# A change to a kernel

A Trainium2 kernel in raw Bass for eight cores. Each change is traced through the code before it is run; then its result is given, and at the end why.

## The inputs

From the reference program:

~~~python
D_MODEL = 1024
BATCH = 8
SEQ = 2048
DEPTH = 1
DEC_BATCH = 128
DEC_SEQ = 4
PAST_LEN = 16384
PAGE_SIZE = 128
N_META = 16
MIX_W = D_MODEL
POOL_W = MIX_W // 2
CONV_W = MIX_W - POOL_W
POOL_WINDOWS = (2, 4, 8, 16)
N_POOL_GROUPS = len(POOL_WINDOWS)
POOL_GC = POOL_W // N_POOL_GROUPS
POOL_BUF = max(POOL_WINDOWS) - 1
CONV_K = 3
D_FF = 2816
EPS = 1e-6
kernel_name = "hybrid_pool_shortconv_convffn_step"
def setup_inputs(seed: int = 0) -> dict:
    key = jax.random.key(seed)
    ks = jax.random.split(key, 20)
    n = jax.random.normal
    f32 = jnp.float32
    return {
        "x_prompt": n(ks[0], (BATCH, SEQ, D_MODEL), f32),
        "x_sample": n(ks[1], (DEC_BATCH, DEC_SEQ, D_MODEL), f32),
        "state_pool": n(ks[2], (DEPTH, DEC_BATCH, POOL_BUF, POOL_W), f32),
        "state_conv": n(ks[3], (DEPTH, DEC_BATCH, CONV_K - 1, CONV_W), f32),
        "state_ffn": n(ks[4], (DEPTH, DEC_BATCH, CONV_K - 1, 2 * D_FF), f32),
        "meta_tokens": n(ks[5], (N_META, D_MODEL), f32),
        "norm_mix": 1.0 + 0.05 * n(ks[6], (DEPTH, D_MODEL), f32),
        "w_in": n(ks[7], (DEPTH, D_MODEL, POOL_W + 3 * CONV_W), f32) * D_MODEL ** -0.5,
        "w_pool": n(ks[8], (DEPTH, N_POOL_GROUPS, POOL_GC, POOL_GC), f32) * POOL_GC ** -0.5,
        "pool_scale": 1.0 + 0.1 * n(ks[9], (DEPTH, POOL_W), f32),
        "conv_w": n(ks[10], (DEPTH, CONV_K, CONV_W), f32) * CONV_K ** -0.5,
        "w_out": n(ks[11], (DEPTH, MIX_W, D_MODEL), f32) * MIX_W ** -0.5,
        "norm_ffn": 1.0 + 0.05 * n(ks[12], (DEPTH, D_MODEL), f32),
        "w_up": n(ks[13], (DEPTH, D_MODEL, 2 * D_FF), f32) * D_MODEL ** -0.5,
        "ffn_conv_w": n(ks[14], (DEPTH, CONV_K, 2 * D_FF), f32) * CONV_K ** -0.5,
        "ffn_conv_b": 0.02 * n(ks[15], (DEPTH, 2 * D_FF), f32),
        "w_down": n(ks[16], (DEPTH, D_FF, D_MODEL), f32) * D_FF ** -0.5,
        "norm_final": 1.0 + 0.05 * n(ks[17], (D_MODEL,), f32),
    }
~~~

## The kernel

This version passes the check below. Parts that the changes do not touch are left out, as marked.

~~~python
from contextlib import ExitStack
import numpy as np
import concourse.bass as bass
import concourse.mybir as mybir
from concourse.bass_utils import run_bass_kernel_spmd
F32 = mybir.dt.float32
BF16 = mybir.dt.bfloat16
AF = mybir.ActivationFunctionType
ALU = mybir.AluOpType
D = 1024
NCORES = 8
SEQ = 2048
NMETA = 16
NSEQ = 16
DSEQ = 4
NPAD = 4
SOFF = NMETA + NPAD
NSM = SOFF + NSEQ * DSEQ
NQ = NSM // 4
DFF = 2816
NFF = 22
EPS = 1e-6
NST = 4
TW = 512
WINDOWS = (2, 4, 8, 16)
NSLOT = 8 + NFF
# ... lines 27 to 29 left out
NW = 4
NX = 5
C_G1, C_G2, C_PS, C_CW, C_FW, C_FB, NCST = 0, 8, 16, 20, 32, 164, 208
ENGS = ("pe", "act", "dve", "pool", "sp")
SAME_ENG_DIST = 1 << 30
class Op:
    __slots__ = ("eng", "fn", "deps", "dsem", "idx", "pos", "sig", "signal")
    def __init__(self, eng, fn, deps, dsem, idx):
        self.eng = eng
        self.fn = fn
        self.deps = deps
        self.dsem = dsem
        self.idx = idx
        self.pos = None
        self.sig = None
        self.signal = False
class Prog:
    def __init__(self):
        self.ops = []
        self.last_writer = {}
        self.readers = {}
    def op(self, eng, fn, reads=(), writes=(), dsem=None):
        deps = set()
        for k in reads:
            w = self.last_writer.get(k)
            if w is not None:
                deps.add(w)
        for k in writes:
            w = self.last_writer.get(k)
            if w is not None:
                deps.add(w)
            deps.update(self.readers.get(k, ()))
        idx = len(self.ops)
        self.ops.append(Op(eng, fn, deps, dsem, idx))
        for k in reads:
            self.readers.setdefault(k, []).append(idx)
        for k in writes:
            self.last_writer[k] = idx
            self.readers[k] = []
        return idx
    def emit(self, nc, final_wait_ops=()):
# ... lines 71 to 75 left out
        for o in ops:
            for d in o.deps:
# ... lines 78 to 80 left out
                elif p.eng != o.eng:
                    p.signal = True
                elif o.eng != "pe" and o.pos - p.pos <= SAME_ENG_DIST:
                    p.signal = True
        for d in final_wait_ops:
# ... lines 86 to 98 left out
        with ExitStack() as es:
            sems = {}
            for k in ["E_" + e for e in ENGS] + dsems:
                sems[k] = es.enter_context(nc.semaphore(k))
            block = es.enter_context(nc.Block())
            def run_stream(ename, eng):
                waited = {}
                for o in streams[ename]:
                    need = {}
                    for d in o.deps:
                        p = ops[d]
                        if p.sig is None:
                            continue
                        if p.dsem is None and p.eng == o.eng and (o.eng == "pe" or o.pos - p.pos > SAME_ENG_DIST):
                            continue
                        s, v = p.sig
# ... lines 115 to 121 left out
                    if o.sig is not None:
                        ins.then_inc(sems[o.sig[0]], 16 if o.dsem is not None else 1)
                if ename == "sp":
                    for d in final_wait_ops:
                        s, v = ops[d].sig
# ... lines 127 to 130 left out
            def _(e):
                run_stream("pe", e)
            @block.scalar
            def _(e):
                run_stream("act", e)
            @block.vector
            def _(e):
                run_stream("dve", e)
            @block.gpsimd
            def _(e):
                run_stream("pool", e)
            @block.sync
            def _(e):
                run_stream("sp", e)
def build_nc():
    nc = bass.Bass("TRN2", target_bir_lowering=False)
    def din(name, shape):
        return nc.dram_tensor(name, shape, F32, kind="ExternalInput").ap()
    def dout(name, shape):
        return nc.dram_tensor(name, shape, F32, kind="ExternalOutput").ap()
# ... lines 151 to 155 left out
    w_pool = din("w_pool", [128, 512])
    cst = din("cst", [128, NCST])
    gfin = din("gfin", [128, D])
    st_pool = din("st_pool", [128, 4 * NSEQ * 15])
# ... lines 160 to 169 left out
    P = Prog()
    finals = []
    with ExitStack() as es:
        def sb(name, shape, dt=F32):
            return es.enter_context(nc.sbuf_tensor(name, shape, dt))
        def psum(name, shape, dt=F32):
            return es.enter_context(nc.psum_tensor(name, shape, dt))
# ... lines 177 to 179 left out
        w_pool_sb = sb("w_pool_sb", [128, 4, 128], BF16)
        cst_sb = sb("cst_sb", [128, NCST])
        gfin_sb = sb("gfin_sb", [128, D])
        ident = sb("ident", [128, 128], BF16)
# ... lines 184 to 188 left out
        hbuf = [sb(f"hbuf{i}", [128, D], BF16) for i in range(3)]
        hT = sb("hT", [128, 8, TW], BF16)
        aT = sb("aT", [128, 8, TW], BF16)
        actT = sb("actT", [128, NFF, TW], BF16)
        sm_arena = sb("sm_arena", [128, 8 * D])
# ... lines 194 to 211 left out
        def sm_keys(lo, hi):
            out = []
            for a, b, ks in sm_parts:
                if a < hi and b > lo:
                    out += [k for k in ks if k not in out]
            return out
# ... lines 218 to 244 left out
        ARENA = 5 * 1028
        arena = sb("arena", [128, ARENA])
        off = 0
        def carve(n):
            nonlocal off
            v = arena[:, off:off + n]
            off += n
            return v
        U = [carve(527) for _ in range(2)]
        AB = [carve(527) for _ in range(2)]
        GC = [carve(512)]
        CV = [carve(514) for _ in range(2)]
        TT = [carve(512) for _ in range(2)]
# ... lines 258 to 263 left out
        G = [psum(f"G{i}", [128, TW]) for i in range(6)]
        TR = [psum(f"TR{i}", [128, 8, 128], BF16) for i in range(2)]
        TRF = [TR[i][:].rearrange("p a b -> p (a b)").bitcast(F32) for i in range(2)]
        NG = len(G)
# ... lines 268 to 272 left out
        def galloc(nref=1):
            assert gfree, "out of PSUM banks (program-order allocation)"
            i = gfree.pop(0)
            gref[i] = nref
            return i
        def gdone(i):
            gref[i] -= 1
            assert gref[i] >= 0
            if gref[i] == 0:
                gfree.append(i)
        def gk(g):
            return ("G", g)
        def gt(g):
            return ("Gt", g)
        def sub(g, k):
            return G[g][:, k * NSM:(k + 1) * NSM]
        S1T = ["arS1_dve", "arS1_pe", "arS1_pool"]
        S3T = ["arS3_act", "arS3_pool"]
        def cc(col):
            return cst_sb[:, col:col + 1]
        wslot += [sm_arena[:, r * D:(r + 1) * D].bitcast(BF16).rearrange("p (a b) -> p a b", b=256) for r in range(1, 8)]
        alias_keys = {NW + r - 1: sm_keys(r * D, (r + 1) * D) for r in range(1, 8)}
        alias_keys_x = sm_keys(0, D)
        x1 = [x1b[:, i, :] for i in range(4)] + [sm_arena[:, 0:D]]
        x1_first = [True]
        def xr_of(s, i):
            return (4 * s + i) % NX
        def load_x1(s, i):
            r = xr_of(s, i)
            r0 = (s * 4 + i) * 128
            extra = []
            if r == NX - 1 and x1_first[0]:
                x1_first[0] = False
                extra = alias_keys_x
            P.op("sp", lambda e: e.dma_start(out=x1[r], in_=xp[r0:r0 + 128, :]),
                 writes=[("x1", r)] + extra, dsem=f"D_x1_{r}")
        load_x1(0, 0)
        P.op("sp", lambda e: e.dma_start(out=cst_sb[:], in_=cst[:, :]), writes=["cst"], dsem="D_cst")
        for i in range(1, 4):
            load_x1(0, i)
        P.op("sp", lambda e: e.dma_start(out=xs_sb[0:NSM, :], in_=xsm[:, :]), writes=["xs"], dsem="D_xs")
        def load_states_s1():
            P.op("sp", lambda e: e.dma_start(out=stc_sb.rearrange("p a b c -> p (a b c)"), in_=st_conv[:, :]),
                 writes=[("stc", j) for j in range(4)], dsem="D_stc")
            P.op("sp", lambda e: e.dma_start(out=stp_sb.rearrange("p a b c -> p (a b c)"), in_=st_pool[:, :]),
                 reads=[("W", 1)], writes=[("stp", j) for j in range(4)], dsem="D_stp")
        def load_states_s3():
            P.op("sp", lambda e: e.dma_start(out=stf_sb.rearrange("p a b c -> p (a b c)"), in_=st_ffn[:, :]),
                 reads=[("aT", 5, 0)], writes=[("stf", c) for c in range(44)], dsem="D_stf")
        def load_gfin():
            P.op("sp", lambda e: e.dma_start(out=gfin_sb[:], in_=gfin[:, :]), writes=["gfin", ("smscr", 1), ("Um", 2), ("UsN", 2), ("UsH", 2)], dsem="D_gfin")
        def mk_consts(e):
            for g, w in enumerate(WINDOWS):
# ... lines 326 to 336 left out
        def mk_ident():
            t = gfin_sb[:, 0:128]
            P.op("pool", lambda e: e.memset(t, 0.0), writes=["gfin"])
            P.op("pool", lambda e: e.affine_select(out=t, in_=t, pattern=[[-1, 128]], compare_op=ALU.not_equal, fill=1.0,
                                                   base=0, channel_multiplier=1), reads=["gfin"], writes=["gfin"])
            P.op("pool", lambda e: e.tensor_copy(out=ident[:], in_=t), reads=["gfin"], writes=["ident"])
        wplan = [t for _ in range(NST) for t in range(NSLOT)]
        resident = []
        def res_dma(dst, src, key, name):
            resident.append((dst, src, key, name))
        for q in range(4):
            res_dma(w_out_sb[:, 2 * q:2 * q + 2, :].rearrange("p a b -> p (a b)"),
# ... lines 349 to 352 left out
        RES_AFTER = {3: (0, 1), 5: (2,), 7: (3,), 11: (4, 5, 6, 7, 8, 9, 10), 16: (11,), 20: (12,), 25: (13,),
                     29: (14,)}
        W_AFTER_X = {0: 0, 1: 2}
# ... lines 356 to 364 left out
        def pump(upto=None):
            while plan:
                kind, i = plan[-1]
                if upto is not None and kind == "w" and i >= upto:
                    return
                if kind == "r":
                    plan.pop()
                    dst, src, key, name = resident[i]
                    P.op("pool", lambda e, dst=dst, src=src: e.dma_start(out=dst, in_=src), writes=key, dsem=name)
                    continue
                if not free_slots:
                    return
                plan.pop()
                slot = free_slots.pop(0)
                slot_of[i] = slot
                extra = []
                if slot >= NW and slot not in alias_done:
                    alias_done.add(slot)
                    extra = alias_keys[slot]
                t = wplan[i]
                P.op("pool", lambda e, slot=slot, t=t: e.dma_start(
                    out=wslot[slot].rearrange("p a b -> p (a b)"), in_=w_str[t, :, :]),
                    reads=[("x1", W_AFTER_X[i])] if i in W_AFTER_X else [], writes=[("W", slot)] + extra, dsem=f"D_w{slot}")
        wuse = [0]
        def next_weights():
            wi = wuse[0]
            wuse[0] += 1
            return slot_of[wi]
        def release(slot):
            free_slots.append(slot)
            pump()
        def norm_stats(src, nrows, junk, junkkey, srckeys, power=False):
            n = nctr[0]
            nctr[0] += 1
            P.op("act", lambda e: e.activation(out=junk, in_=src, func=AF.Square, accum_out=ss_all[0:nrows, n:n + 1]),
                 reads=srckeys, writes=[("ss", n), junkkey])
            if power:
                P.op("pool", lambda e: e.tensor_scalar(out=rs_all[0:nrows, n:n + 1], in0=ss_all[0:nrows, n:n + 1],
                                                       scalar1=1.0 / D, scalar2=EPS, op0=ALU.mult, op1=ALU.add),
                     reads=[("ss", n)], writes=[("rs", n)])
                P.op("pool", lambda e: e.tensor_tensor(out=rs_all[0:nrows, n:n + 1], in0=rs_all[0:nrows, n:n + 1],
                                                       in1=mhalf[0:nrows, :], op=ALU.pow),
                     reads=[("rs", n), "mhalf"], writes=[("rs", n)])
                return n
            P.op("act", lambda e: e.activation(out=rs_all[0:nrows, n:n + 1], in_=ss_all[0:nrows, n:n + 1], func=AF.Sqrt,
                                               scale=1.0 / D, bias=epst[0:nrows, :]),
                 reads=[("ss", n), "epst"], writes=[("rs", n)])
            return n
        def norm_recip(n, nrows):
            P.op("dve", lambda e: e.reciprocal(out=rs_all[0:nrows, n:n + 1], in_=rs_all[0:nrows, n:n + 1]),
                 reads=[("rs", n)], writes=[("rs", n)])
        class Steps:
            def __init__(self, *fns):
                self.fns = list(fns)
            def step(self):
                self.fns.pop(0)()
            def __call__(self):
                while self.fns:
                    self.step()
        def norm_transpose(src, nrows, srckeys, hb, hk, dstT, col0, gcol, dstkeys, power=False):
            hbv = hb[0:nrows, :]
            n = norm_stats(src, nrows, hbv, hk, srckeys, power)
            def scale():
                if power:
                    P.op("dve", lambda e: e.tensor_scalar(out=hbv, in0=src, scalar1=rs_all[0:nrows, n:n + 1],
                                                          scalar2=None, op0=ALU.mult),
                         reads=list(srckeys) + [("rs", n)], writes=[hk])
                    return
                norm_recip(n, nrows)
                P.op("dve", lambda e: e.tensor_scalar(out=hbv, in0=src, scalar1=rs_all[0:nrows, n:n + 1], scalar2=None,
                                                      op0=ALU.mult),
                     reads=list(srckeys) + [("rs", n)], writes=[hk])
            def turn():
                tr = TR[trctr[0] % 2]
                trk = ("TR", trctr[0] % 2)
                trctr[0] += 1
                def do_tr(e):
                    for k in range(8):
                        ins = e.transpose(out=tr[:, k, 0:nrows], in_=hb[0:nrows, k * 128:(k + 1) * 128],
                                          identity=ident[0:nrows, 0:nrows])
                    return ins
                P.op("pe", do_tr, reads=[hk, "ident"], writes=[trk])
                P.op("dve", lambda e: e.tensor_tensor(
                    out=dstT[:, :, col0:col0 + nrows], in0=tr[:, :, 0:nrows],
                    in1=cst_sb[:, gcol:gcol + 8].unsqueeze(2).to_broadcast([128, 8, nrows]), op=ALU.mult),
                    reads=[trk, "cst"], writes=dstkeys)
                if hk in HKI:
                    hfree.append(HKI[hk])
            return Steps(scale, turn)
        def v3(ap, b=4):
            return ap.rearrange("p (a b) -> p a b", b=b)
        hfree = [0, 1, 2]
        HKI = {("hb", i): i for i in range(3)}
        def next_hb(keep=True):
            i = hfree.pop(0)
            if not keep:
                hfree.append(i)
            return hbuf[i], ("hb", i)
        def load_xrot(s, i):
            b = 4 * s + i
            P.op("sp", lambda e: e.dma_start(out=xrot[b % 2][:], in_=xp[b * 128:b * 128 + 128, :]),
                 writes=[("xrot", b % 2)], dsem=f"D_xrot{b % 2}")
        def norm1_block(s, i, power=False):
            if s == 0:
                src, sk = x1[i], ("x1", i)
            else:
                b = 4 * s + i
                src, sk = xrot[b % 2][:], ("xrot", b % 2)
            hb, hk = next_hb()
            return norm_transpose(src, 128, [sk], hb, hk, hT, i * 128, C_G1, [("hT", i)], power)
        def mm_feat(slot, half, rhsT, rhs_keys, ncols, out_ap, g, nk=8, c0=0):
            def f(e):
                for k in range(nk):
                    ins = e.matmul(out_ap, lhsT=wslot[slot][:, k, half * 128:(half + 1) * 128],
                                   rhs=rhsT[:, k, c0:c0 + ncols], start=(k == 0), stop=(k == nk - 1))
                return ins
            P.op("pe", f, reads=[("W", slot)] + rhs_keys, writes=[g] if isinstance(g, tuple) else [gk(g), gt(g)])
        S1_PAIRS = S1_PAIRS_G
        POST_RANK = {("u", False): 0, ("u", True): 0, ("gb", True): 1, ("v", True): 2, ("gc", True): 3, ("gc", False): 1,
                     ("gb", False): 2}
        U_AT = ({3: (1, 1, 4), 2: (2, 2, 5), 1: (4, 4, 8), 0: (7, 7, 8)}, {3: (0,), 2: (1,), 1: (4,), 0: (7,)})
        def stage1(s, mid=None):
            small = (s == 0)
            hkeys = [("hT", i) for i in range(4)]
            slots = {}
            hold = []
            head = {}
            if small:
                for pi in range(2):
                    head[pi] = (next_weights(), [galloc(), galloc()])
                slot, gg = head[0]
                for c0 in (0, 256):
                    for half in range(2):
                        mm_feat(slot, half, hT, [("hT", c0 // 128), ("hT", c0 // 128 + 1)], 256,
                                G[gg[half]][:, c0:c0 + 256], gg[half], c0=c0)
                mid()
                slot, gg = head[1]
                for half in range(2):
                    mm_feat(slot, half, hT, hkeys, TW, G[gg[half]][:, :], gg[half])
            for pi, pair in enumerate(S1_PAIRS):
                if pi in head:
                    slot, gg = head[pi]
                    gsm = galloc(2)
                else:
                    slot = next_weights()
                    gsm = galloc(2) if small else None
                if pi not in head:
                    gg = [galloc(), galloc()]
                    for half in range(2):
                        mm_feat(slot, half, hT, hkeys, TW, G[gg[half]][:, :], gg[half])
                for half, (kind, j) in enumerate(pair):
                    slots[(kind, j)] = (gg[half], gsm, half)
                if small:
                    for half in range(2):
                        mm_feat(slot, half, hTs, ["hTs"], NSM, sub(gsm, half), gsm)
                release(slot)
                for half, (kind, j) in sorted(enumerate(pair), key=lambda t: POST_RANK[t[1][0], "v" in (pair[0][0], pair[1][0])]):
                    g = slots[(kind, j)][0]
                    if kind == "u":
                        main_u_out(j, g)
# ... lines 525 to 539 left out
                    elif kind == "gb":
                        bj = j % 2
                        P.op("dve", lambda e, g=g, j=j, bj=bj: e.tensor_tensor(
                            out=aT[:, 4 + j, :], in0=G[g][:, :], in1=TT[bj], op=ALU.mult),
                            reads=[gk(g), ("TT", bj)], writes=[("aT", 4 + j, i) for i in range(4)] + [gt(g), "arS1_dve"])
                        gdone(g)
                        if small:
                            P.op("dve", lambda e, gsm=gsm, half=half, j=j, bj=bj: e.tensor_tensor(
                                out=v3(aTs[:, 4 + j, :]), in0=v3(sub(gsm, half)), in1=Tcs[bj][:], op=ALU.mult),
                                reads=[gk(gsm), ("Tcs", bj)], writes=[("aTs", 4 + j), gt(gsm)])
                            gdone(gsm)
                if small and pi == 1:
                    scale_wpool()
                if small and pi in (4, 5):
                    fold(2 * pi - 8)
                    fold(2 * pi - 7)
# ... lines 556 to 558 left out
        def small_u(j, gsm, half):
            W = WINDOWS[j]
# ... lines 561 to 571 left out
            def rest():
# ... lines 573 to 582 left out
                    def f(e, cur_m=cur_m, cur_s=cur_s, dst_m=dst_m, dst_s=dst_s, m=m, lo=lo):
                        e.tensor_tensor(out=dst_m[:, lo:31], in0=cur_m[:, lo:31], in1=cur_m[:, lo - m:31 - m], op=ALU.add)
                        return e.tensor_tensor(out=dst_s[:, :, lo:19], in0=cur_s[:, :, lo:19],
                                               in1=cur_s[:, :, lo - m:19 - m], op=ALU.add)
# ... lines 587 to 590 left out
                P.op("pool", lambda e, cur_m=cur_m: e.tensor_tensor(out=cur_m[:, 15:31], in0=cur_m[:, 15:31],
                                                                  in1=invcnt[:, j, :], op=ALU.mult),
                     reads=[("smscr", sc), "invcnt"], writes=[("smscr", sc)])
                def comb(e, cur_m=cur_m, cur_s=cur_s):
                    e.tensor_tensor(out=aTs[:, j, 0:16], in0=cur_m[:, 15:31], in1=um[:, 15:31], op=ALU.subtract)
                    return e.scalar_tensor_tensor(out=v3(aTs[:, j, SOFF:NSM]), in0=cur_s[:, :, 15:19], scalar=1.0 / W,
                                                  in1=us[:, :, 15:19], op0=ALU.mult, op1=ALU.subtract)
                def comb_op():
                    P.op("dve", comb, reads=[("smscr", sc), ("Um", b), ("UsN", b), "invcnt"],
                         writes=[("smscr", sc), ("aTs", j)])
                return comb_op
            return rest
        def main_u_out(j, g):
            b = j % 2
            u = U[b]
            P.op("act", lambda e: e.activation(out=u[:, 15:527], in_=G[g][:, :], func=AF.Copy),
                 reads=[gk(g)] + S3T, writes=[("UN", b), gt(g)])
            gdone(g)
        def main_u(s, j, g):
            W = WINDOWS[j]
# ... lines 611 to 616 left out
            def sums():
# ... lines 618 to 620 left out
                while m < W:
                    lo = 15 - (W - 2 * m)
                    dst = AB[si % 2]
                    P.op("dve", lambda e, cur=cur, dst=dst, m=m, lo=lo: e.tensor_tensor(
                        out=dst[:, lo:527], in0=cur[:, lo:527], in1=cur[:, lo - m:527 - m], op=ALU.add),
                        reads=[("UH", b), ("UN", b), "AB"] + S3T, writes=["AB", "arS1_dve"])
                    cur = dst
                    m *= 2
                    si += 1
                P.op("dve", lambda e, cur=cur: e.scalar_tensor_tensor(
                    out=aT[:, j, :], in0=cur[:, 15:527], scalar=1.0 / W, in1=u[:, 15:527], op0=ALU.mult, op1=ALU.subtract),
                    reads=["AB", ("UN", b)] + S3T, writes=[("aT", j, i) for i in range(4)] + ["arS1_dve"])
            return sums
        def gc_out(g, gsm, half):
            P.op("act", lambda e: e.activation(out=GC[0], in_=G[g][:, :], func=AF.Copy),
                 reads=[gk(g)] + S3T, writes=["GC", gt(g)])
            gdone(g)
            if gsm is not None:
                P.op("act", lambda e: e.activation(out=GCs[:, :], in_=sub(gsm, half), func=AF.Copy),
                     reads=[gk(gsm)], writes=["GCs", gt(gsm)])
                gdone(gsm)
        def small_cv(j, g_v, h_v):
# ... lines 643 to 645 left out
            v_ap = sub(g_v, h_v)
            P.op("dve", lambda e: e.tensor_tensor(out=x[:, :, 2:6], in0=v3(v_ap), in1=v3(GCs[:, :]), op=ALU.mult),
                 reads=[gk(g_v), "GCs"], writes=[("XcvN", b), gt(g_v)])
            gdone(g_v)
            P.op("act", lambda e: e.activation(out=CVsave[:, j, :], in_=x[:, 3, 4:6], func=AF.Copy),
                 reads=[("XcvN", b)], writes=[("CVsave", j)])
            def rest():
                def hist(e):
                    e.tensor_copy(out=x[:, 1:5, 0:2], in_=x[:, 0:4, 4:6])
                    return e.tensor_copy(out=x[:, 5:NQ, 0:2], in_=stc_sb[:, j, :, :])
# ... lines 656 to 658 left out
                P.op("dve", lambda e: e.tensor_scalar(out=t[:], in0=x[:, :, 0:4], scalar1=cc(C_CW + 3 * j), scalar2=None,
                                                      op0=ALU.mult),
                     reads=[("XcvN", b), ("XcvH", b), "cst"], writes=[("Tcs", b)])
                P.op("dve", lambda e: e.scalar_tensor_tensor(out=t[:], in0=x[:, :, 1:5], scalar=cc(C_CW + 3 * j + 1),
                                                              in1=t[:], op0=ALU.mult, op1=ALU.add),
                     reads=[("XcvN", b), ("XcvH", b), ("Tcs", b)], writes=[("Tcs", b)])
                P.op("dve", lambda e: e.scalar_tensor_tensor(out=t[:], in0=x[:, :, 2:6], scalar=cc(C_CW + 3 * j + 2),
                                                              in1=t[:], op0=ALU.mult, op1=ALU.add),
                     reads=[("XcvN", b), ("Tcs", b)], writes=[("Tcs", b)])
            return rest
        def main_cv(s, j, g_v):
# ... lines 670 to 673 left out
            P.op("act", lambda e: e.activation(out=cv[:, 0:2], in_=CVsave[:, j, :], func=AF.Copy),
                 reads=[("CVsave", j)] + S3T, writes=[("CVH", b)])
            P.op("dve", lambda e: e.tensor_tensor(out=cv[:, 2:514], in0=G[g_v][:, :], in1=gcb, op=ALU.mult),
                 reads=[gk(g_v), "GC"] + S3T, writes=[("CVN", b), gt(g_v), "arS1_dve"])
            gdone(g_v)
            P.op("act", lambda e: e.activation(out=CVsave[:, j, :], in_=cv[:, 512:514], func=AF.Copy),
                 reads=[("CVN", b)], writes=[("CVsave", j), "arS1_pool"])
            P.op("dve", lambda e: e.tensor_scalar(out=t, in0=cv[:, 0:512], scalar1=cc(C_CW + 3 * j), scalar2=None,
                                                  op0=ALU.mult),
                 reads=[("CVN", b), ("CVH", b), "cst"] + S3T, writes=[("TT", b)])
            P.op("dve", lambda e: e.scalar_tensor_tensor(out=t, in0=cv[:, 1:513], scalar=cc(C_CW + 3 * j + 1), in1=t,
                                                          op0=ALU.mult, op1=ALU.add),
                 reads=[("CVN", b), ("CVH", b), ("TT", b)], writes=[("TT", b)])
            P.op("dve", lambda e: e.scalar_tensor_tensor(out=t, in0=cv[:, 2:514], scalar=cc(C_CW + 3 * j + 2), in1=t,
                                                          op0=ALU.mult, op1=ALU.add),
                 reads=[("CVN", b), ("TT", b)], writes=[("TT", b), "arS1_dve"])
        def mm_tok(lhsT_of_k, lkey_of_k, nrows, wsb, wkeys, korder, ngrp, ga, gb):
            nk = len(korder)
            per = (nk + ngrp - 1) // ngrp
            for gi in range(0, nk, per):
                ks = korder[gi:gi + per]
                def f(e, ks=ks, gi=gi):
                    for n, k in enumerate(ks):
                        first = (gi + n == 0)
                        lastk = (gi + n == nk - 1)
                        e.matmul(G[ga][0:nrows, :], lhsT=lhsT_of_k(k), rhs=wsb[:, k, 0:512], start=first, stop=lastk)
                        ins = e.matmul(G[gb][0:nrows, :], lhsT=lhsT_of_k(k), rhs=wsb[:, k, 512:1024],
                                       start=first, stop=lastk)
                    return ins
                P.op("pe", f, reads=[lkey_of_k(k) for k in ks] + list(wkeys), writes=[gk(ga), gk(gb), gt(ga), gt(gb)])
        def resid(dst, nrows, dkey, ga, gb):
            def f(e):
                e.tensor_tensor(out=dst[0:nrows, 0:512], in0=G[ga][0:nrows, :], in1=dst[0:nrows, 0:512], op=ALU.add)
                return e.tensor_tensor(out=dst[0:nrows, 512:1024], in0=G[gb][0:nrows, :], in1=dst[0:nrows, 512:1024],
                                       op=ALU.add)
            P.op("dve", f, reads=[gk(ga), gk(gb), dkey], writes=[dkey, gt(ga), gt(gb)])
            gdone(ga)
            gdone(gb)
        S2_KORDER = [4, 5, 3, 2, 6, 1, 7, 0]
        WOUT_KEYS = [("wo", k) for k in range(8)]
        def load_wpool():
            P.op("sp", lambda e: e.dma_start(out=wp_f32, in_=w_pool[:, :]), reads=[("W", 1)], writes=[("actT", 0, i) for i in range(4)]
                 + [("actT", 1, i) for i in range(4)], dsem="D_wpool")
        def scale_wpool():
            for g in range(4):
                P.op("act", lambda e, g=g: e.activation(out=w_pool_sb[:, g, :], in_=wp_f32[:, g * 128:(g + 1) * 128],
                                                        func=AF.Copy, scale=cc(C_PS + g)),
                     reads=[("actT", 0, 0), "cst"], writes=[("wpool", g)])
        def fold(g):
            gab = (galloc(), galloc())
            for h in range(2):
                P.op("pe", lambda e, h=h: e.matmul(G[gab[h]][:, :], lhsT=w_pool_sb[:, g, :],
                                                   rhs=w_out_sb[:, g, h * 512:(h + 1) * 512], start=True, stop=True),
                     reads=[("wpool", g), ("wo", g)], writes=[gk(gab[h]), gt(gab[h])])
            P.op("act", lambda e: e.activation(out=w_out_sb[:, g, 0:512], in_=G[gab[0]][:, :], func=AF.Copy),
                 reads=[gk(gab[0])], writes=[("wo", g), gt(gab[0])])
            P.op("act", lambda e: e.activation(out=w_out_sb[:, g, 512:1024], in_=G[gab[1]][:, :], func=AF.Copy),
                 reads=[gk(gab[1])], writes=[("wo", g), gt(gab[1])])
            gdone(gab[0])
            gdone(gab[1])
        WDOWN_KEYS = [("wdown", q) for q in range(11)]
        def mm_part(lhsT_of_k, lkey_of_k, nrows, wsb, wkeys, ks, first, last, ga, gb):
            def f(e):
                for n, k in enumerate(ks):
                    st, sp = first and n == 0, last and n == len(ks) - 1
                    e.matmul(G[ga][0:nrows, :], lhsT=lhsT_of_k(k), rhs=wsb[:, k, 0:512], start=st, stop=sp)
                    ins = e.matmul(G[gb][0:nrows, :], lhsT=lhsT_of_k(k), rhs=wsb[:, k, 512:1024], start=st, stop=sp)
                return ins
            P.op("pe", f, reads=[lkey_of_k(k) for k in ks] + list(wkeys), writes=[gk(ga), gk(gb), gt(ga), gt(gb)])
        def s2_mm(i, ks, first, last, gab):
            mm_part(lambda k: aT[:, k, i * 128:(i + 1) * 128], lambda k: ("aT", k, i), 128, w_out_sb,
                    [("wo", k) for k in ks],
                    ks, first, last, *gab)
        def s2_post(s, i, gab):
            r = xr_of(s, i)
            resid(x1[r], 128, ("x1", r), *gab)
            hb, hk = next_hb()
            return norm_transpose(x1[r], 128, [("x1", r)], hb, hk, aT, i * 128, C_G2, [("aT", k, i) for k in range(8)])
        def s2_block(s, i):
            gab = (galloc(), galloc())
            s2_mm(i, S2_KORDER, True, True, gab)
            return s2_post(s, i, gab)
        def s2_small_mm(mid):
            ga, gb = galloc(), galloc()
            ks = S2_KORDER[:5]
            mm_part(lambda k: aTs[:, k, 0:NSM], lambda k: ("aTs", k), NSM, w_out_sb, WOUT_KEYS, ks, True, False, ga, gb)
            mid()
            ks = S2_KORDER[5:]
            mm_part(lambda k: aTs[:, k, 0:NSM], lambda k: ("aTs", k), NSM, w_out_sb, WOUT_KEYS, ks, False, True, ga, gb)
            return ga, gb
        def s2_small_post(ga, gb):
            resid(xs_sb, NSM, "xs", ga, gb)
            return norm_transpose(xs_sb[0:NSM, :], NSM, ["xs"], hs, "hs", aTs, 0, C_G2, [("aTs", k) for k in range(8)])
        t1ctr = [0]
        x3ctr = [0]
        def stage3(s, hook=None):
            small = (s == 0)
            last = (s == NST - 1)
            akeys = [("aT", k, i) for k in range(8) for i in range(4)]
            askeys = [("aTs", k) for k in range(8)]
            prev_tail = None
            nslot = next_weights()
            def small_mm(slot):
                i = trctr[0] % 2
                trctr[0] += 1
                for half in range(2):
                    mm_feat(slot, half, aTs, askeys, NSM, TRF[i][:, half * NSM:(half + 1) * NSM], ("TR", i))
                return i
            def post(j, gs, gsm):
                ti = t1ctr[0] % NT1P
                t1ctr[0] += 1
                tp = T1p[ti]
                kh = [("T1h", ti, h) for h in range(2)]
                kb = [("T1b", ti, h) for h in range(2)]
                kt = [("T1t", ti, h) for h in range(2)]
                cs = (j, NFF + j)
                ek = [("Esave", c) for c in cs]
                for h in range(2):
                    c, g = cs[h], gs[h]
                    P.op("act", lambda e, tp=tp, g=g, c=c, h=h: e.activation(
                        out=tp[:, h, 2:514], in_=G[g][:, :], func=AF.Identity, scale=cc(C_FW + 3 * c), bias=cc(C_FB + c)),
                        reads=[gk(g), "cst"] + S1T, writes=[kb[h], kt[h], gt(g)])
                def tail():
                    P.op("act", lambda e: e.activation(out=EsV[:, :, j, :], in_=tp[:, :, 512:514], func=AF.Copy),
                         reads=kt, writes=ek + ["arS3_act"])
                    P.op("act", lambda e: e.activation(out=tp[:, 1, 0:512], in_=tp[:, 1, 0:512], func=AF.Silu),
                         reads=[kh[1], kb[1]], writes=[kh[1], kb[1]])
                    P.op("pool", lambda e: e.tensor_tensor(out=actT[:, j, :], in0=tp[:, 1, 0:512], in1=tp[:, 0, 0:512],
                                                           op=ALU.mult),
                         reads=kh + kb, writes=[("actT", j, i) for i in range(4)] + ["arS3_pool"])
                def rest(gsm=gsm):
# ... lines 805 to 817 left out
                    for h in range(2):
                        c, g = cs[h], gs[h]
                        P.op("dve", lambda e, g=g, c=c, h=h: e.scalar_tensor_tensor(
                            out=tp[:, h, 1:513], in0=G[g][:, :], scalar=cc(C_FW + 3 * c + 1), in1=tp[:, h, 1:513],
                            op0=ALU.mult, op1=ALU.add),
                            reads=[gk(g), kh[h], kb[h], kt[h], "cst"], writes=[kh[h], kb[h], kt[h], gt(g)])
                    for h in range(2):
                        c, g = cs[h], gs[h]
# ... lines 826 to 828 left out
                        P.op("dve", lambda e, g=g, c=c, h=h: e.scalar_tensor_tensor(
                            out=tp[:, h, 0:512], in0=G[g][:, :], scalar=cc(C_FW + 3 * c + 2), in1=tp[:, h, 0:512],
                            op0=ALU.mult, op1=ALU.add),
                            reads=[gk(g), kh[h], kb[h], "cst"], writes=[kh[h], kb[h], gt(g)])
                        gdone(g)
                    prev_tail = tail
# ... lines 835 to 839 left out
            for j in range(NFF):
                slot = nslot
                gs = [galloc(), galloc()]
                if small and j == 0:
                    for half in range(2):
                        mm_feat(slot, half, aT, [("aT", k, i) for k in range(8) for i in range(3)], 384,
                                G[gs[half]][:, 0:384], gs[half])
                    hook(0)
                    for half in range(2):
                        mm_feat(slot, half, aT, [("aT", k, 3) for k in range(8)], 128,
                                G[gs[half]][:, 384:512], gs[half], c0=384)
                    slot0, rest0 = slot, post(0, gs, None)
                    nslot = next_weights()
                    continue
                for half in range(2):
                    mm_feat(slot, half, aT, akeys, TW, G[gs[half]][:, :], gs[half])
                if small and j == 1:
                    rest = post(j, gs, None)
                    hook(1)
# ... lines 859 to 877 left out
        def small_bufs(j):
            xi = j % 2
            return X3p[xi], T3p[xi], ("X3N", xi), ("X3H", xi), ("T3", xi), (j, NFF + j)
        def small_A(j, gsm):
            x, t, kx, kxh, ktt, cs = small_bufs(j)
            P.op("act", lambda e: e.activation(out=x[:, :, :, 2:6],
                                               in_=TRF[gsm][:, 0:2 * NSM].rearrange("p (h q t) -> p h q t", h=2, t=4),
                                               func=AF.Copy),
                 reads=[("TR", gsm)], writes=[kx])
            def hist(e):
                e.tensor_copy(out=x[:, :, 1:5, 0:2], in_=x[:, :, 0:4, 4:6])
                return e.tensor_copy(out=x[:, :, 5:NQ, 0:2], in_=stfV[:, :, j, :, :])
            P.op("pool", hist, reads=[kx, ("stf", cs[0]), ("stf", cs[1]), "zeros"], writes=[kxh])
            P.op("pool", lambda e: e.tensor_copy(out=stfV[:, :, j, :, :], in_=x[:, :, 5:NQ, 4:6]),
                 reads=[kx, kxh], writes=[("stf", cs[0]), ("stf", cs[1])])
        def small_B(j):
            x, t, kx, kxh, ktt, cs = small_bufs(j)
            for h in range(2):
# ... lines 896 to 899 left out
                else:
                    fn = lambda e, c=c: e.tensor_scalar(out=t[:, 0], in0=x[:, 0, :, 0:4], scalar1=cc(C_FW + 3 * c),
                                                        scalar2=cc(C_FB + c), op0=ALU.mult, op1=ALU.add)
                P.op(("pool", "act")[h], fn,
                     reads=[kx, kxh, "cst"], writes=[(ktt, h)])
            for tap in (1, 2):
                for h in range(2):
                    c = cs[h]
                    P.op("dve", lambda e, h=h, c=c, tap=tap: e.scalar_tensor_tensor(
                        out=t[:, h], in0=x[:, h, :, tap:tap + 4], scalar=cc(C_FW + 3 * c + tap), in1=t[:, h],
                        op0=ALU.mult, op1=ALU.add),
                        reads=[kx, kxh, (ktt, h), "cst"], writes=[(ktt, h)])
        def small_C(j):
            x, t, kx, kxh, ktt, cs = small_bufs(j)
            P.op("act", lambda e: e.activation(out=t[:, 1], in_=t[:, 1], func=AF.Silu),
                 reads=[(ktt, 1)], writes=[(ktt, 1)])
            P.op("pool", lambda e: e.tensor_tensor(out=v3(actTs[:, j, :]), in0=t[:, 1], in1=t[:, 0], op=ALU.mult),
                 reads=[(ktt, 0), (ktt, 1)], writes=[("actTs", j)])
        def final_norm_store(dst, nrows, dkey, junk, junkkey, out_ap, src_rows, dsem):
            n = norm_stats(dst[0:nrows, :], nrows, junk, junkkey, [dkey])
            def out():
                norm_recip(n, nrows)
                P.op("dve", lambda e: e.scalar_tensor_tensor(
                    out=dst[0:nrows, :], in0=dst[0:nrows, :], scalar=rs_all[0:nrows, n:n + 1], in1=gfin_sb[0:nrows, :],
                    op0=ALU.mult, op1=ALU.mult), reads=[dkey, ("rs", n), "gfin"], writes=[dkey])
                lo, hi = src_rows
                finals.append(P.op("sp", lambda e: e.dma_start(out=out_ap, in_=dst[lo:hi, :]), reads=[dkey], dsem=dsem))
            return out
        def s4_mm(i, ks, first, last, gab):
            mm_part(lambda k: actT[:, k, i * 128:(i + 1) * 128], lambda k: ("actT", k, i), 128, w_down_sb, WDOWN_KEYS,
                    ks, first, last, *gab)
        def s4_post(s, i, gab):
            r = xr_of(s, i)
            resid(x1[r], 128, ("x1", r), *gab)
            r0 = (s * 4 + i) * 128
            hb, hk = next_hb(False)
            return final_norm_store(x1[r], 128, ("x1", r), hb[:, :], hk, yp[r0:r0 + 128, :], (0, 128), f"D_y_{r}")
        ALLK = list(range(NFF))
        def s4_block(s, i):
            gab = (galloc(), galloc())
            s4_mm(i, ALLK, True, True, gab)
            return lambda: s4_post(s, i, gab)
        def s4_last(s, i):
            r = xr_of(s, i)
            x, xk = x1[r], ("x1", r)
            hb, hk = next_hb(False)
            r0 = (s * 4 + i) * 128
            g = (galloc(), galloc())
            n = nctr[0]
            nctr[0] += 2
            for h in range(2):
                hs_ = slice(h * 512, (h + 1) * 512)
                kk = (xk, h)
                def f(e, h=h, hs_=hs_):
                    for k in ALLK:
                        ins = e.matmul(G[g[h]][:, :], lhsT=actT[:, k, i * 128:(i + 1) * 128], rhs=w_down_sb[:, k, hs_],
                                       start=(k == 0), stop=(k == NFF - 1))
                    return ins
# ... lines 958 to 961 left out
                gdone(g[h])
                P.op("act", lambda e, h=h, hs_=hs_: e.activation(out=hb[:, hs_], in_=x[:, hs_], func=AF.Square,
                                                                 accum_out=ss_all[:, n + h:n + h + 1]),
                     reads=[kk], writes=[("ss", n + h), hk])
                if h == 0:
                    P.op("dve", lambda e: e.tensor_scalar(out=ss_all[:, n:n + 1], in0=ss_all[:, n:n + 1], scalar1=1.0 / D,
                                                          scalar2=EPS, op0=ALU.mult, op1=ALU.add),
                         reads=[("ss", n)], writes=[("ss", n)])
            P.op("act", lambda e: e.activation(out=rs_all[:, n:n + 1], in_=ss_all[:, n + 1:n + 2], func=AF.Sqrt,
                                               scale=1.0 / D, bias=ss_all[:, n:n + 1]),
                 reads=[("ss", n), ("ss", n + 1)], writes=[("rs", n)])
            norm_recip(n, 128)
            for h, eng in ((0, "sp"), (1, "act")):
                hs_ = slice(h * 512, (h + 1) * 512)
                kk = (xk, h)
                P.op("dve", lambda e, hs_=hs_: e.scalar_tensor_tensor(
                    out=x[:, hs_], in0=x[:, hs_], scalar=rs_all[:, n:n + 1], in1=gfin_sb[:, hs_], op0=ALU.mult,
                    op1=ALU.mult), reads=[kk, ("rs", n), "gfin"], writes=[kk])
                finals.append(P.op(eng, lambda e, hs_=hs_: e.dma_start(out=yp[r0:r0 + 128, hs_], in_=x[:, hs_]),
                                   reads=[kk], dsem=f"D_yl{h}"))
        def s4_small():
            ga, gb = galloc(), galloc()
            mm_tok(lambda k: actTs[:, k, 0:NSM], lambda k: ("actTs", k), NSM, w_down_sb, WDOWN_KEYS, ALLK, 1, ga, gb)
            resid(xs_sb, NSM, "xs", ga, gb)
            return final_norm_store(xs_sb, NSM, "xs", hs[0:NSM, :], "hs", ys[:, :], (SOFF, NSM), "D_ys")
        def window(s):
            nx2 = s + 2 if s + 2 < NST else None
            def n1(i):
                return norm1_block(nx2, i) if nx2 is not None else (lambda: None)
# ... lines 991 to 1020 left out
            gab = (galloc(), galloc())
            s4_mm(3, ALLK[0:8], True, False, gab)
            n2[3].step()
            n2[2].step()
            s4_mm(3, ALLK[8:16], False, False, gab)
            n2[3].step()
            s4_mm(3, ALLK[16:NFF], False, True, gab)
            return lambda: s4_post(s, 3, gab)()
        def sample_state_outputs():
            finals.append(P.op("sp", lambda e: e.dma_start(out=o_pool_s[:, :], in_=stp_sb.rearrange("p a b c -> p (a b c)")),
                               reads=[("stp", j) for j in range(4)], dsem="D_o4"))
            finals.append(P.op("sp", lambda e: e.dma_start(out=o_conv_s[:, :], in_=stc_sb.rearrange("p a b c -> p (a b c)")),
                               reads=[("stc", j) for j in range(4)], dsem="D_o5"))
            finals.append(P.op("sp", lambda e: e.dma_start(out=o_ffn_s[:, :], in_=stf_sb.rearrange("p a b c -> p (a b c)")),
                               reads=[("stf", c) for c in range(44)], dsem="D_o6"))
        def prompt_state_outputs():
            finals.append(P.op("sp", lambda e: e.dma_start(out=o_pool_p[:, :], in_=Usave[:].rearrange("p a b -> p (a b)")),
                               reads=[("Usave", j) for j in range(4)], dsem="D_o1"))
            finals.append(P.op("sp", lambda e: e.dma_start(out=o_conv_p[:, :], in_=CVsave[:].rearrange("p a b -> p (a b)")),
                               reads=[("CVsave", j) for j in range(4)], dsem="D_o2"))
            finals.append(P.op("sp", lambda e: e.dma_start(out=o_ffn_p[:, :], in_=OFp[:].rearrange("p a b -> p (a b)")),
                               reads=[("OFp", c) for c in range(44)], dsem="D_o3"))
        P.op("dve", lambda e: e.memset(epst[:], EPS), writes=["epst"])
# ... lines 1044 to 1052 left out
        def keep_busy(n):
            def f(e):
                for _ in range(n):
                    ins = e.matmul(G[5][:, 0:128], lhsT=ident[:], rhs=ident[:], start=True, stop=True)
                return ins
            P.op("pe", f, reads=["ident"], writes=[gk(5), gt(5)])
# ... lines 1059 to 1071 left out
        nb[3].step()
        nbs = norm_transpose(xs_sb[0:NSM, :], NSM, ["xs"], hs, "hs", hTs, 0, C_G1, ["hTs"])
        nbs.step()
        after = stage1(0, nbs)
# ... lines 1076 to 1095 left out
        def n1_start(i):
            n1s[i] = norm1_block(1, i, True)
        def n1_scale(i):
            n1s[i].step()
            if i < 2:
                load_xrot(1, i + 2)
        def n1_turn(i):
            n1s[i].step()
# ... lines 1104 to 1107 left out
        def s3_hook(j):
            if j == 0:
                n2.append(s2_small_post(*gab_s))
                n2[3]()
            elif j == 1:
                n2[4]()
            for fn, i in N1_AT.get(j, ()):
                fn(i)
        for s in range(NST):
# ... lines 1117 to 1125 left out
            if last:
                prompt_state_outputs()
                gabs = [(galloc(), galloc()) for _ in range(2)]
                for i in range(2):
                    s4_mm(i, ALLK[0:NFF - 3], True, False, gabs[i])
                for i in range(2):
                    for k in ALLK[NFF - 3:]:
                        s4_mm(i, [k], False, k == NFF - 1, gabs[i])
                    s4_post(s, i, gabs[i])()
                s4_block(s, 2)()()
# ... lines 1136 to 1143 left out
        P.emit(nc, final_wait_ops=finals)
    return nc
def _col(v, n):
    return np.ascontiguousarray(np.asarray(v, np.float32).reshape(n, 128).T)
_NC_CACHE = {}
def kernel(x_prompt, x_sample, state_pool, state_conv, state_ffn, meta_tokens,
# ... lines 1150 to 1154 left out
    meta_tokens = f(meta_tokens)
    cst = np.zeros((128, NCST), np.float32)
    cst[:, C_G1:C_G1 + 8] = _col(norm_mix[0], 8)
    cst[:, C_G2:C_G2 + 8] = _col(norm_ffn[0], 8)
    cst[:, C_PS:C_PS + 4] = _col(pool_scale[0], 4)
    cw = f(conv_w)[0]
    cst[:, C_CW:C_CW + 12] = cw.reshape(3, 4, 128).transpose(2, 1, 0).reshape(128, 12)
    fw = f(ffn_conv_w)[0]
    cst[:, C_FW:C_FW + 132] = fw.reshape(3, 44, 128).transpose(2, 1, 0).reshape(128, 132)
    cst[:, C_FB:C_FB + 44] = _col(f(ffn_conv_b)[0], 44)
    gfin = np.ascontiguousarray(np.broadcast_to(f(norm_final)[None, :], (128, D)))
    wi0, wu0 = f(w_in)[0].reshape(8, 128, 2048), f(w_up)[0].reshape(8, 128, 2 * DFF)
# ... lines 1167 to 1176 left out
    shared = {
        "w_str": w_str,
        "w_out": np.ascontiguousarray(f(w_out)[0].reshape(8, 128, D).transpose(1, 0, 2)).reshape(128, 8 * D),
        "w_down": np.ascontiguousarray(f(w_down)[0].reshape(NFF, 128, D).transpose(1, 0, 2)).reshape(128, NFF * D),
        "w_pool": np.ascontiguousarray(f(w_pool)[0].transpose(2, 0, 1)).reshape(128, 512), "cst": cst, "gfin": gfin,
    }
    in_maps = []
# ... lines 1184 to 1200 left out
    R = res.results
    y_prompt = np.stack([R[c]["yp"] for c in range(NCORES)], axis=0)
    y_sample = np.concatenate([R[c]["ys"].reshape(NSEQ, DSEQ, D) for c in range(NCORES)], axis=0)
    def unp(name, nch, rows):
        return np.stack([R[c][name].reshape(128, nch, rows).transpose(2, 1, 0).reshape(rows, nch * 128)
                         for c in range(NCORES)], axis=0)[None]
    def uns(name, nch, rows):
        return np.concatenate([R[c][name].reshape(128, nch, NSEQ, rows).transpose(2, 3, 1, 0).reshape(NSEQ, rows, nch * 128)
                               for c in range(NCORES)], axis=0)[None]
# ... lines 1210 to 1214 left out
~~~

## The check

Each version is built for the chip and then run in the instruction-level simulator with its race detector on. The run must end, and the outputs must be finite and agree with the reference within bounds. A version can fail by a data race, a semaphore race, a deadlock, NaN or inf, wrong values, a read of memory that it has not written, or a refusal by the build. The simulator fills memory that was never written with NaN and refuses most reads of bytes that still belong to an earlier tile.

## Change 1, to the kernel above

~~~diff
--- before.py
+++ after.py
@@ -421,7 +421,7 @@
             def __call__(self):
                 while self.fns:
                     self.step()
-        def norm_transpose(src, nrows, srckeys, hb, hk, dstT, col0, gcol, dstkeys, power=False):
+        def norm_transpose(src, nrows, srckeys, hb, hk, dstT, col0, gcol, dstkeys, power=False, dma=False):
             hbv = hb[0:nrows, :]
             n = norm_stats(src, nrows, hbv, hk, srckeys, power)
             def scale():
@@ -434,7 +434,19 @@
                 P.op("dve", lambda e: e.tensor_scalar(out=hbv, in0=src, scalar1=rs_all[0:nrows, n:n + 1], scalar2=None,
                                                       op0=ALU.mult),
                      reads=list(srckeys) + [("rs", n)], writes=[hk])
+            def turn_dma():
+                dst = dstT[:, :, col0:col0 + 128]
+                P.op("sp", lambda e: e.dma_start_transpose(out=dst, in_=hb[:, :]), reads=[hk], writes=dstkeys,
+                     dsem="D_turn")
+                P.op("dve", lambda e: e.tensor_tensor(
+                    out=dst, in0=dst, in1=cst_sb[:, gcol:gcol + 8].unsqueeze(2).to_broadcast([128, 8, 128]), op=ALU.mult),
+                    reads=["cst"], writes=dstkeys)
+                if hk in HKI:
+                    hfree.append(HKI[hk])
             def turn():
+                if dma:
+                    turn_dma()
+                    return
                 tr = TR[trctr[0] % 2]
                 trk = ("TR", trctr[0] % 2)
                 trctr[0] += 1
@@ -471,7 +483,7 @@
                 b = 4 * s + i
                 src, sk = xrot[b % 2][:], ("xrot", b % 2)
             hb, hk = next_hb()
-            return norm_transpose(src, 128, [sk], hb, hk, hT, i * 128, C_G1, [("hT", i)], power)
+            return norm_transpose(src, 128, [sk], hb, hk, hT, i * 128, C_G1, [("hT", i)], power, dma=(s >= 1))
         def mm_feat(slot, half, rhsT, rhs_keys, ncols, out_ap, g, nk=8, c0=0):
             def f(e):
                 for k in range(nk):
@@ -748,7 +760,8 @@
             r = xr_of(s, i)
             resid(x1[r], 128, ("x1", r), *gab)
             hb, hk = next_hb()
-            return norm_transpose(x1[r], 128, [("x1", r)], hb, hk, aT, i * 128, C_G2, [("aT", k, i) for k in range(8)])
+            return norm_transpose(x1[r], 128, [("x1", r)], hb, hk, aT, i * 128, C_G2, [("aT", k, i) for k in range(8)],
+                                  dma=(s >= 1 and i < 3))
         def s2_block(s, i):
             gab = (galloc(), galloc())
             s2_mm(i, S2_KORDER, True, True, gab)
~~~

### Trace

1. The hunks in order.
   - Hunk 1 adds the parameter `dma=False` to `norm_transpose`.
   - Hunk 2 adds `turn_dma`. It issues a transposing DMA on `sp` from `hb[:, :]` ([128, 1024] BF16) into `dstT[:, :, col0:col0 + 128]` ([128, 8, 128] BF16) with `dsem="D_turn"`. A DVE multiply by the gain then runs in place, and `hk` is freed. `turn` branches to it, so `TR` and `trctr` are not touched.
   - Hunk 3 sets `dma=(s >= 1)` for `norm1_block`, with destination `hT` and key `("hT", i)`.
   - Hunk 4 sets `dma=(s >= 1 and i < 3)` in `s2_post`, with destination `aT` and keys `("aT", k, i)`. `s2_small_post` and the small norm1 keep the PE path.

2. Operand rules. The Trainium skill's page on DMA states that a DMA transpose is issued from SP or ACT, writes SBUF, takes 2-byte dtypes, needs a partition count that is a multiple of 16, and needs 32-byte alignment. Here the queue is `sp`, both ends are BF16 and there are 128 partitions. `col0` is 0, 128, 256 or 384, so block offsets are 0, 256, 512 and 768 bytes. Rows of `dstT` are TW = 512 elements, or 1024 bytes apart. All offsets are multiples of 32 relative to the tensor.

3. Shape. The input is 128 x 1024 and its transpose is 1024 x 128. The output holds 128 * 8 * 128 = 131072 elements, the same count. The PE path puts column `k*128 + p` of row r at `[p, k, r]`. The intended DMA mapping is the same split of the 1024 rows into eight groups of 128. The Trainium skill does not say how the builder maps a three-dimensional output, so this point cannot be claimed as a fault.

4. Is more than one transposing stream in flight? Every added transpose is on `sp`, and no printed line transposes by DMA on `act` or `pool`. The printed lines also carry no remote traffic. The cross-stream corruption needs two streams, so it closes.

5. Is the data ordered around one turn? The DMA has `reads=[hk]`, so it waits for the DVE scale. It has `writes=dstkeys`, so it waits for the last writer and for PE readers of that block. In the second half of the kernel, `s2_mm` reads `("aT", k, i)` for the same i before `s2_post` overwrites it. The multiply has `writes=dstkeys`, whose last writer is the DMA, so DVE waits on `D_turn`. The matmuls then see the multiply as last writer. Reuse of `hb` makes the ACT Square a writer of `hk`, which pulls in the DMA as a reader. The keys are complete if each semaphore value really names its DMA.

6. Could the added `sp` waits close a cycle? Each dependency index points to an earlier op, and each stream keeps program order. No backward wait arises from the new ops. A load behind a turn is only delayed.

7. Does a value of `D_turn` name one DMA? Each turn adds 16: the first makes 16, the second 32, and so on. The multiply after turn n waits for 16n. The skill's DMA page says that two DMAs in flight on one semaphore let a wait pass early, because the later DMA's engines or immediate increments fill the count. Being on the same `sp` queue does not order completion. Turn n+1 must therefore be issued only after turn n is known complete.

8. What holds turn n+1 back? `P.op` adds dependencies only by key, and `D_turn` is not a key. The destination of block i+1 has different keys from block i. The source is another of the three `hbuf`. The remaining route is indirect: `sp` waits for the scale of block i+1 on DVE. If that scale follows multiply n on DVE, the wait for multiply n comes first and the order holds. If the scale was put on DVE before multiply n, it proves nothing about DMA n.

9. Which order do the printed calls use? In `window` the tail reads `n2[3].step()`, `n2[2].step()`, later `n2[3].step()`. This is scale of block 3, then turn of block 2, then turn of block 3. The kernel's style is thus to scale a block before turning the preceding one. Block 3 itself stays on PE, so this exact pair does not put two transposes in flight. The same pattern for blocks 1 and 2, or between an `n1` block and an `n2` block, would do so. Lines 991 to 1020 are left out, so those pairs are not visible.

10. The first DMA turns come in stage 3 of s = 0, through `n1_start`, `n1_scale` and `n1_turn`. These are split into separate hooks so that scale and turn can be apart. `N1_AT` lies in a left-out part. With scale 1 ahead of turn 0, turn 0 targets value 16 and turn 1 targets 32. Turn 1 needs only scale 1 and old readers of `("hT", 1)`, so it can be issued while DMA 0 still holds back some increments. Then `>= 16` can be met by increments of both.

11. Could other `sp` traffic restore the order? A `y` store waits for a DVE result, and if that result follows multiply n, every later `sp` instruction is behind DMA n. In windows such stores occur per block. `load_xrot(1, i + 2)` sits in `n1_scale` and waits only for the earlier load of that `xrot` and its readers, namely a Square and a scale, possibly before multiply n. The protection is accidental and depends on unseen placement. By contrast the existing `D_x1_{r}`, `D_xrot{b % 2}` and `D_w{slot}` names are per buffer, and buffer reuse waits for consumers of the prior DMA.

12. Weighing. Data keys, dtype, alignment and stream exclusivity close by the printed lines. The open fault is the single `D_turn` over turns that write independent blocks from independent `hb` buffers, under a schedule that visibly runs scales ahead of turns. Any adjacent such pair lets a wait be met by different increments. The remaining risks are a refusal over the three-dimensional transpose output, and a pass if each pair is separated by a wait on DVE. The forecast is a semaphore race on `D_turn`.

Verdict before the run: it fails with a semaphore race (chance of passing: 27 in 100).

### Result

The version failed with a semaphore race.

~~~text
SemaphoreRace: DVE (I-6159) waits for semaphore $134 D_turn >= 16, which can be met by SP (I-8700) (incremented it to 16) and also by SP (I-8701) (incremented it to 32): on hardware the wait may pass after either.
~~~

## Trying a fix

Step 10 found it: DVE (I-6159) is a gain multiply waiting for `D_turn` >= 16, turn I-8700 makes 16, and unordered turn I-8701 makes 32. A repair needs one semaphore per in-flight turn; the `hb` buffer names it, since its reuse waits for the earlier DMA.

~~~diff
--- before.py
+++ after.py
@@ -438,5 +438,5 @@
                 dst = dstT[:, :, col0:col0 + 128]
                 P.op("sp", lambda e: e.dma_start_transpose(out=dst, in_=hb[:, :]), reads=[hk], writes=dstkeys,
-                     dsem="D_turn")
+                     dsem=f"D_turn{hk[1]}")
                 P.op("dve", lambda e: e.tensor_tensor(
                     out=dst, in0=dst, in1=cst_sb[:, gcol:gcol + 8].unsqueeze(2).to_broadcast([128, 8, 128]), op=ALU.mult),
~~~

Turns in flight now use different buffers and counters. On one counter, the next turn follows the scale, which follows the Square that writes `hk` and waits for the old DMA, so its increment is ordered after those counted. Two semaphores are added, a small count. The main new risk is a fault hidden until now: the mapping of the three-dimensional transpose output, which would show as wrong values or a refusal. Chance of passing: 77 in 100.

The patched version passed the check.

The pass confirms that one counter per `hb` buffer is enough and that the three-dimensional transpose output is taken with agreeing values in the simulator; the version was not run on a chip. The patch cures the fault: it adds no wait between turns on different buffers and keeps every DMA turn of the change. The try said that a repair needs one semaphore per turn in flight; that is too strict. Keeping `D_turn` and ordering each turn after the wait on the turn before it, or after that turn's increments, would also remove the race, but would hold the turns apart.

## Why change 1 failed

A count names one DMA only if the next DMA on that semaphore is ordered after the wait, or after the increments which that wait counted. `P.op` orders by data keys alone, so a shared `dsem` draws no edge. Before the change these turns were PE ops on that engine's own semaphore, raised in program order.

A chip would be harmed too: the Trainium skill's DMA page says one queue does not order completion. The multiply could take stale bytes.

The trace in hindsight. The forecast was right. Steps 7 and 8 decided it: the count of 16 per turn, and the missing key between turns. Steps 9 to 11 leaned on left-out lines (the body of `window`, `N1_AT`) for how near the turns stand; the message settles that at least one pair is unordered. The patched version settles the doubts of steps 3 and 12 about the three-dimensional output: the build takes it and the values agree in the simulator. It has no second fault that the check sees.

To carry over. When an added DMA names a fixed semaphore and is issued repeatedly for rotating buffers, check that each issue is ordered, by a buffer key or by any other chain of waits, after the wait on the previous count or after the increments which that wait counted. Otherwise add such an order, or give each buffer its own semaphore, provided that reuse of the buffer waits for its earlier DMA.
